# A change to a kernel

A Trainium2 kernel in Tile. Each change is traced through the code before it is run; then its result is given, and at the end why.

## The inputs

From the reference program:

~~~python
D_MODEL = 2048
BATCH = 1
SEQ = 256
DEPTH = 2
N_HEADS = 8
HEAD_DIM = 128
ATTN_W = N_HEADS * HEAD_DIM
CONV_CH = D_MODEL // 2
CONV_K = 31
FFN_HIDDEN = ((8 * D_MODEL // 3 + 255) // 256) * 256
PLE_DIM = 256
Q_BLOCK = 128
EPS = 1e-6
IN_COLS = 2 * CONV_CH + 3 * ATTN_W + N_HEADS + 2 * D_MODEL
NEG_INF = -1e30
kernel_name = "hybrid_conformer_fox_gated_trunk"
_drawn_inputs = setup_inputs
def setup_inputs(seed: int = 0) -> dict:
    key = jax.random.key(seed)
    ks = jax.random.split(key, 20)
    f32 = jnp.float32
    def w(k, shape, fan_in):
        return jax.random.normal(k, shape, f32) * (fan_in ** -0.5)
    def gain(k, shape):
        return 1.0 + 0.02 * jax.random.normal(k, shape, f32)
    return {
        "x": jax.random.normal(ks[0], (BATCH, SEQ, D_MODEL), f32),
        "p": jax.random.normal(ks[1], (DEPTH, BATCH, SEQ, PLE_DIM), f32),
        "norm_mix_g": gain(ks[2], (DEPTH, D_MODEL)),
        "w_in": w(ks[3], (DEPTH, D_MODEL, IN_COLS), D_MODEL),
        "b_forget": 2.0 + 0.1 * jax.random.normal(ks[4], (DEPTH, N_HEADS), f32),
        "conv_w": w(ks[5], (DEPTH, CONV_K, CONV_CH), CONV_K),
        "conv_b": 0.02 * jax.random.normal(ks[6], (DEPTH, CONV_CH), f32),
        "conv_ln_g": gain(ks[7], (DEPTH, CONV_CH)),
        "conv_ln_b": 0.02 * jax.random.normal(ks[8], (DEPTH, CONV_CH), f32),
        "w_conv_out": w(ks[9], (DEPTH, CONV_CH, D_MODEL), CONV_CH),
        "w_attn_out": w(ks[10], (DEPTH, ATTN_W, D_MODEL), ATTN_W),
        "w_out": w(ks[11], (DEPTH, D_MODEL, D_MODEL), D_MODEL),
        "norm_ffn_g": gain(ks[12], (DEPTH, D_MODEL)),
        "w_gate_up": w(ks[13], (DEPTH, D_MODEL, 2 * FFN_HIDDEN), D_MODEL),
        "w_down": w(ks[14], (DEPTH, FFN_HIDDEN, D_MODEL), FFN_HIDDEN),
        "norm_ple_g": gain(ks[15], (DEPTH, D_MODEL)),
        "w_ple_gate": w(ks[16], (DEPTH, D_MODEL, D_MODEL), D_MODEL),
        "w_ple_proj": w(ks[17], (DEPTH, PLE_DIM, D_MODEL), PLE_DIM),
        "final_g": gain(ks[18], (D_MODEL,)),
    }
def setup_inputs(seed=0):
    import zlib
    import numpy as np
    out = dict(_drawn_inputs(seed))
    spreads = {}
    factors = {'norm_mix_g': 4.308,
     'b_forget': 3.949,
     'conv_b': 3.081,
     'conv_ln_g': 5.787,
     'conv_ln_b': 6.8,
     'norm_ffn_g': 3.315,
     'norm_ple_g': 8.0,
     'final_g': 2.844}
    for name, (base, spread) in spreads.items():
        noise = np.random.default_rng([zlib.crc32(name.encode()), seed]).standard_normal(out[name].shape)
        drawn = base * np.exp(spread * noise) if base else spread * noise
        out[name] = __import__('jax').numpy.asarray(drawn.astype(out[name].dtype))
    for name, factor in factors.items():
        out[name] = (out[name] * factor).astype(out[name].dtype)
    return out
~~~

## The kernel

This version passes the check below.

~~~python
import math
from collections import deque
from contextlib import ExitStack
import concourse.bass as bass
import concourse.tile as tile
from concourse import mybir
from concourse._compat import with_exitstack
from concourse.masks import make_identity
F32 = mybir.dt.float32
F32R = mybir.dt.float32r
AF = mybir.ActivationFunctionType
ALU = mybir.AluOpType
AX = mybir.AxisListType
P = 128
D = 2048
S = 256
L = 2
H = 8
HD = 128
CH = 1024
CK = 31
FF = 5632
EPS = 1e-6
NEG = -1e30
KD = D // P
KC = CH // P
N4 = D // 512
NV = 3 * KD + KC * CK + 3 * KC
FFN_PARTS = (3, 4, 4)
PAIRS = 28
WARM = 14
RAWS = 8
FAST = (2, 1)
CONV = 7
PAUSE = 2 * CONV, lambda: None
GLU, VALUE, KEY, QUERY, GATE_A, GATE_B = (0, 2), (4, 5), (6, 8), (7, 9), 10, 14
@with_exitstack
def trunk(ctx, tc, xT, xR, pT, wI, wF, wC, wA, wOut, wGU, wD, wPG, wPP, vec, bF, gF, out):
    nc = tc.nc
    pool = lambda name, bufs, **kw: ctx.enter_context(tc.tile_pool(name=name, bufs=bufs, **kw))
    const = pool("const", 1)
    pairs = pool("pairs", PAIRS)
    raws = pool("raws", RAWS)
    whs = pool("whs", 5)
    wls = pool("wls", 5)
    tmps = pool("tmps", 4)
    keep = pool("keep", 2)
    pmm = pool("pmm", 2, space=bass.MemoryType.PSUM)
    pms = pool("pms", 4, space=bass.MemoryType.PSUM)
    act, dve, pe = nc.scalar, nc.vector, nc.tensor
    uid = iter(range(1 << 30))
    def pair(dtype=F32):
        return pairs.tile([P, 2, 512], dtype, tag="pair", name=f"pair{next(uid)}")
    def tmp():
        return tmps.tile([P, 512], F32, tag="tmp", name=f"tmp{next(uid)}")
    def small(n=2):
        return keep.tile([P, 16], F32, tag="small", name=f"small{next(uid)}", bufs=8)[:, :n]
    def bank_mm():
        return pmm.tile([P, 2, 512], F32, tag="mm", name=f"mm{next(uid)}")
    def bank_ms():
        return pms.tile([P, 512], F32, tag="ms", name=f"ms{next(uid)}")
    turns = deque()
    tasks = deque()
    background = deque()
    credit = [0]
    def run():
        for _ in range(len(turns)):
            turns.popleft()()
        if tasks:
            tasks.popleft()()
    def fill(n):
        credit[0] += n
        while background and credit[0] > 0:
            cost, op = background.popleft()
            credit[0] -= cost
            op()
        if not background:
            credit[0] = 0
    xt = const.tile([P, 2, D], F32, tag="xt", name="xt")
    vecs = const.tile([P, L * NV], F32, tag="vecs", name="vecs")
    bfs = const.tile([P, L, H], F32, tag="bfs", name="bfs")
    ident = const.tile([P, P], F32, tag="ident", name="ident")
    make_identity(nc, ident)
    ones = const.tile([P, P], F32, tag="ones", name="ones")
    nc.gpsimd.memset(ones, 1.0)
    inv_c = const.tile([P, 1], F32, tag="inv_c", name="inv_c")
    nc.gpsimd.memset(inv_c, 1.0 / CH)
    mean_c = const.tile([P, P], F32, tag="mean_c", name="mean_c")
    nc.gpsimd.memset(mean_c, 1.0 / CH)
    mhalf = const.tile([P, 2], F32, tag="mhalf", name="mhalf")
    nc.gpsimd.memset(mhalf, -0.5)
    upper = const.tile([P, S], F32, tag="upper", name="upper")
    nc.gpsimd.memset(upper, 1.0)
    nc.gpsimd.affine_select(
        out=upper[:, :P], in_=upper[:, :P], compare_op=ALU.is_ge, fill=0.0, base=0,
        pattern=[[1, P]], channel_multiplier=-1,
    )
    cmask = const.tile([P, S], F32, tag="cmask", name="cmask")
    nc.gpsimd.memset(cmask, 0.0)
    nc.gpsimd.affine_select(
        out=cmask[:, P:], in_=cmask[:, P:], compare_op=ALU.is_ge, fill=NEG, base=0,
        pattern=[[-1, P]], channel_multiplier=1,
    )
    nident = const.tile([P, P], F32R, tag="nident", name="nident")
    lf = const.tile([P, 2, P], F32, tag="lf", name="lf")
    nc.gpsimd.memset(lf, 0.0)
    def fetch(src):
        raw = raws.tile([P, 2, 512], F32, tag="raw", name=f"raw{next(uid)}")
        nc.sync.dma_start(raw.rearrange("p k n -> p (k n)"), src)
        return raw
    def split(raw):
        h = whs.tile([P, 2, 512], F32R, tag="wh", name=f"wh{next(uid)}")
        l = wls.tile([P, 2, 512], F32R, tag="wl", name=f"wl{next(uid)}")
        act.activation(h, raw, AF.Copy)
        dve.tensor_tensor(l, raw, h.bitcast(F32), op=ALU.subtract)
        recent[0] = h
        return h, l
    recent = [None]
    def fetch_first(src):
        parts = []
        keep = tc.keep_in_program_order
        for half in range(2):
            raw = raws.tile([P, 2, 512], F32, tag="raw", name=f"raw{next(uid)}")
            h = whs.tile([P, 2, 512], F32R, tag="wh", name=f"wh{next(uid)}")
            l = wls.tile([P, 2, 512], F32R, tag="wl", name=f"wl{next(uid)}")
            c = half * 1024
            if half == 0:
                for k in range(2):
                    nc.scalar.dma_start(raw[:, k, :], src[:, k * 512 : (k + 1) * 512])
                warm()
                load_x(0, 2, 4)
            else:
                nc.sync.dma_start(raw.rearrange("p k n -> p (k n)"), src[:, c : c + 1024])
            for k in range(2):
                keep(act.activation(h[:, k, :], raw[:, k, :], AF.Copy))
                keep(dve.tensor_tensor(l[:, k, :], raw[:, k, :], h[:, k, :].bitcast(F32), op=ALU.subtract))
                take(0, 2 * half + k, 2 * half + k + 1, keep)
            parts.append((h, l))
        return parts
    class Sum:
        def __init__(self, n, bank):
            self.n, self.left, self.bank = n, n, bank
        @property
        def t(self):
            return self.bank()
        def add(self, xh, xl, wh, wl):
            start = self.left == self.n
            self.left -= 1
            pe.matmul(self.t, lhsT=xh, rhs=wh, start=start, stop=False)
            pe.matmul(self.t, lhsT=xh, rhs=wl, start=False, stop=False)
            pe.matmul(self.t, lhsT=xl, rhs=wh, start=False, stop=self.left == 0)
    def once(make):
        made = []
        def get():
            if not made:
                made.append(make())
            return made[0]
        return get
    def sums_of_blocks(n1, n2=None):
        t = once(bank_mm)
        return t, Sum(n1, lambda: t()[:, 0, :]), Sum(n1 if n2 is None else n2, lambda: t()[:, 1, :])
    def plain(sums, xs, k0, parts, blocks=range(2)):
        h, l = parts
        for kk in range(2):
            for b in blocks:
                xh, xl = xs[k0 + kk]
                sums[b].add(xh(b), xl(b), h[:, kk, :], l[:, kk, :])
    def await_x(xs, ks):
        while not all(k in xs for k in ks):
            assert turns or tasks
            run()
    def chunk(groups, xs, first=False):
        n = sum(len(ks) for _, ks in groups)
        if n == 2:
            sums = [Sum(n, once(bank_ms)) for _ in range(2)]
        else:
            t, *sums = sums_of_blocks(n)
        for src, ks in groups:
            if first:
                parts = fetch_first(src)
                first = False
            else:
                parts = [split(fetch(src[:, o * 512 : (o + 2) * 512])) for o in range(0, len(ks), 2)]
            await_x(xs, ks)
            for j, p in enumerate(parts):
                plain(sums, xs, ks[2 * j], p)
            run()
            fill(CONV)
        return t() if n > 2 else [b.t for b in sums]
    def fast_chunks(fast, w1, w2, xs, ks, first, by_block=None):
        nf, nk = 2 * len(fast), 4 * len(ks)
        p1, q5, q6, q7 = (Sum(nf, once(bank_ms)) for _ in range(4))
        c1, c11, c12 = sums_of_blocks(nf + nk)
        c2, c21, c22 = sums_of_blocks(nf + nk, nk)
        if by_block is not None:
            c22 = Sum(nk, once(bank_ms))
        left = deque()
        for w, sums in ((w1, (c11, c12)), (w2, (c21, c22))):
            for g, k0 in enumerate(ks):
                for half in range(2):
                    left.append((w[len(fast) + g][:, half * 1024 : (half + 1) * 1024], sums, k0 + 2 * half))
        state = dict(quiet=True)
        def go(n=1):
            for _ in range(n):
                src, sums, k0 = left.popleft()
                parts = split(fetch(src))
                await_x(xs, (k0, k0 + 1))
                plain(sums, xs, k0, parts)
                if not state["quiet"]:
                    fill(CONV // 2 + len(left) % 2)
                    run()
        def product(to, operand, raw):
            h, l = split(raw)
            xh, xl = operand
            for kk in range(2):
                to.add(xh(kk), xl(kk), h[:, kk, :], l[:, kk, :])
        add = lambda o, a, b: dve.tensor_tensor(o, a, b, op=ALU.add)
        sub = lambda o, a, b: dve.tensor_tensor(o, a, b, op=ALU.subtract)
        u1, u2 = pair(), pair()
        for g, f in enumerate(fast):
            a11, sm = fetch(w1[g][:, :1024]), fetch(w2[g][:, :1024])
            nc.gpsimd.dma_start(sm.rearrange("p k n -> p (k n)"), w1[g][:, :1024], accum_op=ALU.add)
            a22, a12 = fetch(w2[g][:, 1024:]), fetch(w1[g][:, 1024:])
            product(p1, f(B11), a11)
            product(c21, f(N4X), a22)
            go()
            product(c11, f(B21), a12)
            if len(left) > 2 * len(ks):
                go()
            if nk == 8 and len(fast) == 1:
                run()
            product(q7, f(T3), sm)
            add(sm, sm, a22)
            product(q6, f(T2), sm)
            sub(a11, sm, a11)
            product(q5, f(M1), a11)
            add(a12, a12, sm)
            product(c12, f(B22), a12)
        act.activation(u1[:, 0, :], p1.t, AF.Copy)
        sub(u1[:, 1, :], u1[:, 0, :], q6.t)
        add(u2[:, 0, :], u1[:, 1, :], q7.t)
        add(u1[:, 1, :], u1[:, 1, :], q5.t)
        add(u2[:, 1, :], u2[:, 0, :], q5.t)
        state["quiet"] = False
        go(len(left) - 2 * len(ks))
        add(u1, u1, c1())
        first(u1)
        if by_block is None:
            go(len(left))
            sub(u2, c2(), u2)
            return u2
        go(len(left) - 4)
        held = [(split(fetch(src)), k0) for src, _, k0 in left]
        for b, c in enumerate((c21, c22)):
            for parts, k0 in held:
                plain([c, c], xs, k0, parts, [b])
            sub(u2[:, b, :], c.t, u2[:, b, :])
            by_block(b, u2)
    def by_four(w, n=N4):
        return [(w[g], range(4 * g, 4 * g + 4)) for g in range(n)]
    def halves(o, src, scale=None, done=lambda op: op):
        hi, lo = o[..., :S], o[..., S:]
        if scale is None:
            act.activation(hi, src, AF.Copy)
            dve.tensor_tensor(lo, src, hi.bitcast(F32), op=ALU.subtract)
        else:
            done(act.activation(hi, src, AF.Copy, scale=scale))
            done(dve.scalar_tensor_tensor(lo, src, scale, hi.bitcast(F32), op0=ALU.mult, op1=ALU.subtract))
    def turned(src):
        for half in range(2):
            pt = bank_ms()
            for kk in range(2):
                for b in range(2):
                    c = (2 * half + kk) * P
                    pe.transpose(pt[:, kk * S + b * P : kk * S + (b + 1) * P], src(b)[:, c : c + P], ident)
            yield half, pt.rearrange("p (k s) -> p k s", k=2)
    def by_blocks(o):
        return (lambda b: o[:, b * P : (b + 1) * P]), (lambda b: o[:, S + b * P : S + (b + 1) * P])
    B11, B12, B21, B22, M1, T2, T3, N4X = range(8)
    class Fast:
        def __init__(self):
            self.f = None
        def take(self, half, pt, gains=None):
            src = pt.rearrange("p k (b s) -> p b k s", b=2)
            if half == 0:
                self.f = [pair().rearrange("p a (n k s) -> p (a n) k s", n=2, k=2) for _ in range(2)]
            to = self.f[0][:, 2 * half : 2 * half + 2]
            if gains is None:
                act.activation(to, src, AF.Copy)
            else:
                for kk in range(2):
                    act.activation(to[:, :, kk, :], src[:, :, kk, :], AF.Copy, scale=gains[kk])
            if half == 1:
                self.make()
        def make(self):
            f = lambda n: self.f[n // 4][:, n % 4]
            sub = lambda o, a, b, op: dve.tensor_tensor(f(o), f(a), f(b), op=op)
            sub(M1, B11, B12, ALU.subtract)
            sub(T2, M1, B22, ALU.add)
            sub(T3, B22, B12, ALU.subtract)
            sub(N4X, B21, T2, ALU.subtract)
            self.h, self.l = [], []
            for t in self.f:
                h, l = (pair(F32R).rearrange("p a b -> p (a b)") for _ in range(2))
                t = t.rearrange("p n k s -> p (n k s)")
                act.activation(h, t, AF.Copy)
                dve.tensor_tensor(l, t, h.bitcast(F32), op=ALU.subtract)
                self.h.append(h.rearrange("p (n k s) -> p n k s", n=4, k=2))
                self.l.append(l.rearrange("p (n k s) -> p n k s", n=4, k=2))
            self.f = None
        def __call__(self, which):
            h, l = self.h[which // 4][:, which % 4], self.l[which // 4][:, which % 4]
            return (lambda kk: h[:, kk, :]), (lambda kk: l[:, kk, :])
        def column_tiles(self):
            for k in range(4):
                j, kk = divmod(k, 2)
                yield (
                    lambda b, j=j, kk=kk: self.h[0][:, 2 * j + b, kk, :],
                    lambda b, j=j, kk=kk: self.l[0][:, 2 * j + b, kk, :],
                )
        def both(self):
            for k in range(4):
                j, kk = divmod(k, 2)
                yield self.h[0][:, 2 * j : 2 * j + 2, kk, :], self.l[0][:, 2 * j : 2 * j + 2, kk, :]
    def operand(xs, k0, src, fast=None):
        for half, pt in turned(src):
            if fast is not None:
                fast.take(half, pt)
                continue
            o = pair(F32R)
            halves(o, pt)
            for kk in range(2):
                xs[k0 + 2 * half + kk] = by_blocks(o[:, kk, :])
        if fast is not None:
            xs.update(zip(range(k0, k0 + 4), fast.column_tiles()))
    class Norm:
        def __init__(self, gcol, fast=0):
            self.gcol, self.xs, self.tiles = gcol, {}, {}
            self.fast = [Fast() for _ in range(fast)]
            self.ss = small(8)
        def gain(self, k):
            return vecs[:, self.gcol + k : self.gcol + k + 1]
        def squares(self, n, blocks=range(2)):
            for b in blocks:
                act.activation(
                    tmp(), xt[:, b, n * 512 : (n + 1) * 512], AF.Square,
                    accum_out=self.ss[:, b * 4 + n : b * 4 + n + 1],
                )
        def turn(self, n):
            for half, pt in turned(lambda b: xt[:, b, n * 512 : (n + 1) * 512]):
                if n < len(self.fast):
                    self.fast[n].take(half, pt, [self.gain(4 * n + 2 * half + kk) for kk in range(2)])
                    if half == 1:
                        self.xs.update(zip(range(4 * n, 4 * n + 4), self.fast[n].column_tiles()))
                    continue
                o = pair(F32R)
                for kk in range(2):
                    k = 4 * n + 2 * half + kk
                    halves(o[:, kk, :], pt[:, kk, :], self.gain(k))
                    self.tiles[k] = o[:, kk, :]
                    self.xs[k] = by_blocks(self.tiles[k])
        def finish(self, blocks=2, b=0):
            if b == 0:
                self.rt = keep.tile([P, 2], F32, tag="rt", name=f"rt{next(uid)}", bufs=3)
            ms = small(blocks)
            ss = self.ss[:, 4 * b : 4 * (b + blocks)]
            dve.tensor_reduce(ms, ss.rearrange("p (b n) -> p b n", b=blocks), axis=AX.X, op=ALU.add)
            dve.tensor_scalar(ms, ms, 1.0 / D, EPS, op0=ALU.mult, op1=ALU.add)
            nc.gpsimd.tensor_tensor(self.rt[:, b : b + blocks], ms, mhalf[:, :blocks], op=ALU.pow)
        def r(self, b):
            return self.rt[:, b : b + 1]
    def advance(norm, n):
        norm.squares(n)
        turns.append(lambda: norm.turn(n))
        if n == N4 - 1:
            norm.finish()
    def rstd_c(q):
        ps = [bank_ms() for _ in range(2)]
        ms = small()
        for b in range(2):
            pe.matmul(ps[b][:, :1], lhsT=q[:, b * P : (b + 1) * P], rhs=inv_c, start=True, stop=True)
        for b in range(2):
            dve.tensor_scalar(ms[:, b : b + 1], ps[b][:, :1], EPS, None, op0=ALU.add)
        rt = small()
        nc.gpsimd.tensor_tensor(rt, ms, mhalf, op=ALU.pow)
        ps2 = bank_ms()
        dg = tmp()
        dve.tensor_scalar(dg[:, :P], ident, rt[:, 0:1], None, op0=ALU.mult)
        act.activation(dg[:, P:S], ident, AF.Copy, scale=rt[:, 1:2])
        pe.matmul(ps2[:, :S], lhsT=ones, rhs=dg[:, :S], start=True, stop=True)
        rb = keep.tile([P, S], F32, tag="lsum", name=f"rb{next(uid)}", bufs=1)
        act.activation(rb, ps2[:, :S], AF.Copy)
        return rb
    norm = Norm(0)
    xin = [pair() for _ in range(4)]
    def load_x(q, lo=0, hi=4):
        nc.sync.dma_start(
            xin[q].rearrange("p a b -> p (a b)")[:, lo * S : hi * S],
            xT[:, 4 * q + lo : 4 * q + hi, :].rearrange("p k s -> p (k s)"),
        )
    def take(q, lo=0, hi=4, done=lambda op: op):
        for k in range(lo, hi):
            if k % 2 == 0:
                o = pair(F32R)
                norm.tiles[4 * q + k], norm.tiles[4 * q + k + 1] = o[:, 0, :], o[:, 1, :]
            norm.xs[4 * q + k] = by_blocks(norm.tiles[4 * q + k])
            halves(
                norm.tiles[4 * q + k], xin[q].rearrange("p a b -> p (a b)")[:, k * S : (k + 1) * S],
                norm.gain(4 * q + k), done,
            )
    nc.sync.dma_start(vecs[:, :KD], vec[:, :KD])
    load_x(0, 0, 2)
    def warm():
        act.activation(small(), ones[:, :2], AF.Copy)
        t = bank_ms()
        for _ in range(WARM):
            pe.matmul(t[:, :P], lhsT=ones, rhs=ones, start=True, stop=True)
    def early():
        norm.fast = [Fast() for _ in range(2)]
        for q, f in enumerate(norm.fast):
            for j in range(2):
                f.take(
                    j, xin[q][:, j, :].rearrange("p (k s) -> p k s", k=2),
                    [norm.gain(4 * q + 2 * j + kk) for kk in range(2)],
                )
            norm.xs.update(zip(range(4 * q, 4 * q + 4), f.column_tiles()))
    def rest(q):
        def go():
            take(q)
            load_x(q + 1) if q < 3 else None
            turns.append(rest(q + 1) if q < 3 else lambda: late(0))
        return go
    def late(b):
        if b < 2:
            act.activation(xt[:, b, :1], recent[0][:, 0, :1], AF.Copy)
            nc.sync.dma_start(xt[:, b, :], xR[:, b, :])
            turns.append(lambda: late(b + 1))
            return
        nc.sync.dma_start(vecs[:, KD:], vec[:, KD:])
        nc.sync.dma_start(bfs, bF.rearrange("l h -> (l h)").partition_broadcast(P))
        for n in range(N4):
            norm.squares(n)
        norm.finish()
        turns.append(early)
    for i in range(L):
        base = i * NV
        g_ffn, g_ple, c_w = base + KD, base + 2 * KD, base + 3 * KD
        c_b = c_w + KC * CK
        c_lg, c_lb = c_b + KC, c_b + 2 * KC
        col = lambda n: vecs[:, n : n + 1]
        def project(c, first=False):
            return chunk(by_four(wI[i, c]), norm.xs, first)
        u, cv = [], []
        def conv_ops(cs):
            for j in range(CK):
                for c in cs:
                    def op(c=c, j=j):
                        w = col(c_w + c * CK + j)
                        if j == 0:
                            dve.tensor_scalar(
                                cv[c], u[c][:, :S], w, col(c_b + c), op0=ALU.mult, op1=ALU.add
                            )
                        else:
                            dve.scalar_tensor_tensor(
                                cv[c], u[c][:, j : j + S], w, cv[c], op0=ALU.mult, op1=ALU.add,
                            )
                    yield 1, op
        def conv_in(hh, us):
            for half, pt in turned(lambda b: us[:, b, :]):
                for kk in range(2):
                    c = len(u)
                    uc = pairs.tile([P, 2, 512], F32, tag="pair", name=f"pair{next(uid)}") if c % 3 == 0 else None
                    if uc is not None:
                        conv_in.tile = uc.rearrange("p a b -> p (a b)")
                    uc = conv_in.tile[:, (c % 3) * 320 : (c % 3) * 320 + CK - 1 + S]
                    nc.gpsimd.memset(uc[:, : CK - 1], 0.0)
                    act.activation(uc[:, CK - 1 :], pt[:, kk, :], AF.Copy)
                    u.append(uc)
                    if c % 4 == 0:
                        conv_in.out = pair()
                    cv.append(conv_in.out[:, (c % 4) // 2, (c % 2) * S : (c % 2 + 1) * S])
                c = len(u)
                background.extend(conv_ops([c - 2, c - 1]))
        for hh in range(2):
            first = i == 0 and hh == 0
            if first:
                turns.append(lambda: (load_x(1), turns.append(rest(1))))
            pa = project(GLU[hh], first)
            at, gt = pair(), pair()
            act.activation(at, pa, AF.Copy)
            pg = project(GLU[hh] + 1)
            for b in range(2):
                act.activation(gt[:, b, :], pg[:, b, :], AF.Sigmoid, scale=norm.r(b))
                dve.scalar_tensor_tensor(
                    at[:, b, :], at[:, b, :], norm.r(b), gt[:, b, :], op0=ALU.mult, op1=ALU.mult
                )
            turns.append(lambda hh=hh, at=at: conv_in(hh, at))
        wf = tmps.tile([P, KD, H], F32, tag="tmp", name=f"wf{next(uid)}")
        nc.sync.dma_start(wf, wF[i].rearrange("p (k h) -> p k h", h=H))
        wfc = tmps.tile([P, KD, 2, H], F32R, tag="tmp", name=f"wfc{next(uid)}")
        act.activation(wfc[:, :, 0, :], wf, AF.Copy)
        dve.tensor_tensor(wfc[:, :, 1, :], wf, wfc[:, :, 0, :].bitcast(F32), op=ALU.subtract)
        fls = tmp()
        chs = keep.tile([P, 512], F32R, tag="chs", name=f"chs{next(uid)}", bufs=1)
        ct = keep.tile([P, 16], F32, tag="ct", name=f"ct{next(uid)}", bufs=1)
        def logits():
            pf = bank_ms()
            lhsT = lambda k: wfc[:, k].rearrange("p a h -> p (a h)")
            for k in range(8, KD):
                pe.matmul(pf[:16, :], lhsT=lhsT(k), rhs=norm.tiles[k], start=(k == 8), stop=False)
            for k, (hi, lo) in enumerate(part for f in norm.fast for part in f.both()):
                pe.matmul(pf[:16, :S], lhsT=lhsT(k), rhs=hi, start=False, stop=False)
                pe.matmul(pf[:16, S:], lhsT=lhsT(k), rhs=lo, start=False, stop=(k == 7))
            act.activation(fls[:16, :], pf[:16, :], AF.Copy)
        def log_forget():
            pf = bank_ms()
            for b in range(2):
                for n in range(2):
                    c = b * 32 + n * 16
                    pe.transpose(
                        pf[:, c : c + 16], fls[:16, n * S + b * P : n * S + (b + 1) * P], ident[:16, :16]
                    )
            fl = small(16)
            dve.tensor_reduce(
                fl.rearrange("p (b h) -> p b h", h=H),
                pf[:, :64].rearrange("p (b m h) -> p b h m", b=2, h=H), axis=AX.X, op=ALU.add,
            )
            for b in range(2):
                dve.scalar_tensor_tensor(
                    fl[:, b * H : (b + 1) * H], fl[:, b * H : (b + 1) * H], norm.r(b), bfs[:, i, :],
                    op0=ALU.mult, op1=ALU.add,
                )
            ab = small(16)
            dve.tensor_scalar(ab, fl, -1.0, None, op0=ALU.mult)
            dve.tensor_tensor(ab, ab, fl, op=ALU.min)
            e = small(16)
            act.activation(e, ab, AF.Exp)
            z = small(16)
            dve.tensor_scalar(z, e, 2.0, None, op0=ALU.add)
            dve.reciprocal(z, z)
            dve.tensor_tensor(z, z, e, op=ALU.mult)
            z2 = small(16)
            dve.tensor_tensor(z2, z, z, op=ALU.mult)
            s = small(16)
            dve.tensor_scalar(s, z2, 1.0 / 17, 1.0 / 15, op0=ALU.mult, op1=ALU.add)
            for m in range(13, 0, -2):
                dve.tensor_tensor(s, s, z2, op=ALU.mult)
                dve.tensor_scalar(s, s, 1.0 / m, None, op0=ALU.add)
            dve.tensor_tensor(s, s, z, op=ALU.mult)
            dve.tensor_scalar(fl, fl, 0.0, None, op0=ALU.min)
            for b in range(2):
                sl = slice(b * H, (b + 1) * H)
                dve.scalar_tensor_tensor(lf[:, b, :H], s[:, sl], -2.0, fl[:, sl], op0=ALU.mult, op1=ALU.add)
        def running_sums():
            pc = bank_ms()
            pe.matmul(pc[:, :S], lhsT=lf[:, 0, :], rhs=upper, start=True, stop=False)
            pe.matmul(pc[:, P:S], lhsT=lf[:, 1, :], rhs=upper[:, :P], start=False, stop=True)
            halves(chs, pc[:, :S])
            pt0 = bank_ms()
            pe.matmul(pt0[:, :H], lhsT=upper[:, :P], rhs=lf[:, 0, :H], start=True, stop=True)
            act.activation(ct[:, :H], pt0[:, :H], AF.Copy)
            pt1 = bank_ms()
            pe.matmul(pt1[:, :H], lhsT=upper[:, P:], rhs=lf[:, 0, :H], start=True, stop=False)
            pe.matmul(pt1[:, :H], lhsT=upper[:, :P], rhs=lf[:, 1, :H], start=False, stop=True)
            act.activation(ct[:, H:], pt1[:, :H], AF.Copy)
        tasks.extend([logits, log_forget, *[lambda: None] * 3, running_sums])
        v = []
        for gq in range(2):
            pv_ = project(VALUE[gq])
            t = pair()
            for b in range(2):
                act.activation(t[:, b, :], pv_[:, b, :], AF.Copy, scale=norm.r(b))
            v.append(t)
        if i == 0:
            act.activation(nident, ident, AF.Copy, scale=-1.0)
        rq = keep.tile([P, 2], F32, tag="rq", name=f"rq{next(uid)}", bufs=1)
        dve.tensor_scalar(rq, norm.rt, 1.0 / math.sqrt(HD), None, op0=ALU.mult)
        kT, qT = {}, {}
        o_att = {}
        o_pairs = {}
        def by_column(c, to, h0, r):
            pp = project(c)
            t = pair()
            for b in range(2):
                act.activation(t[:, b, :], pp[:, b, :], AF.Copy, scale=r[:, b : b + 1])
            def turn():
                for half, pt in turned(lambda b: t[:, b, :]):
                    if half == 0:
                        turn.o = pair()
                    act.activation(turn.o[:, half, :], pt.rearrange("p k s -> p (k s)"), AF.Copy)
                    for kk in range(2):
                        to[h0 + 2 * half + kk] = turn.o[:, half, kk * S : (kk + 1) * S]
            turns.append(turn)
        def scores(hd):
            st = {}
            def sc():
                q, kt = qT[hd], kT[hd]
                st["p"] = tmp()
                for b in range(2):
                    n = (b + 1) * P
                    ps = bank_ms()
                    pe.matmul(ps[:, :n], lhsT=q[:, b * P : n], rhs=kt[:, :n], start=True, stop=False)
                    row = nident[:, hd : hd + 1].to_broadcast([P, P])
                    pe.matmul(ps[:, :n], lhsT=row, rhs=chs[:, S : S + n], start=False, stop=False)
                    pe.matmul(ps[:, :n], lhsT=row, rhs=chs[:, :n], start=False, stop=True)
                    t = st["p"][:, b * P : b * P + n]
                    dve.scalar_tensor_tensor(
                        t, ps[:, :n], ct[:, b * H + hd : b * H + hd + 1],
                        cmask[:, S - n :], op0=ALU.add, op1=ALU.add,
                    )
                    nm = small(3)
                    dve.tensor_reduce(nm[:, 0:1], t, axis=AX.X, op=ALU.max, negate=True)
                    act.activation(t, t, AF.Exp, bias=nm[:, 0:1], accum_out=nm[:, 1:2])
                    dve.reciprocal(nm[:, 2:3], nm[:, 1:2])
                    dve.tensor_scalar(t, t, nm[:, 2:3], None, op0=ALU.mult)
            def tr():
                pr = st["p"]
                pt = bank_ms()
                for n in range(3):
                    pe.transpose(pt[:, n * P : (n + 1) * P], pr[:, n * P : (n + 1) * P], ident)
                tt = tmp()
                act.activation(tt[:, : S + P], pt[:, : S + P], AF.Copy)
                st["t"] = tt
            def pv():
                tt = st["t"]
                po = bank_ms()
                vh = v[hd // 4]
                hs = slice((hd % 4) * HD, (hd % 4 + 1) * HD)
                pe.matmul(po[:, :S], lhsT=vh[:, 0, hs], rhs=tt[:, :S], start=True, stop=False)
                pe.matmul(po[:, P:S], lhsT=vh[:, 1, hs], rhs=tt[:, S : S + P], start=False, stop=True)
                if hd % 2 == 0:
                    o_pairs[hd // 2] = pair(F32R)
                o = o_pairs[hd // 2][:, hd % 2, :]
                halves(o, po[:, :S])
                o_att[hd] = by_blocks(o)
            return sc, tr, pv
        def attend(h0):
            heads = [scores(h0 + n) for n in range(4)]
            for n in range(4 + 2):
                if n >= 2:
                    tasks.append(heads[n - 2][2])
                if 1 <= n <= 4:
                    tasks.append(heads[n - 1][1])
                if n < 4:
                    tasks.append(heads[n][0])
        for hh in range(2):
            by_column(KEY[hh], kT, 4 * hh, norm.rt)
            by_column(QUERY[hh], qT, 4 * hh, rq)
            turns.append(lambda hh=hh: attend(4 * hh))
        o_conv = {}
        def conv_norm():
            sm = tmp()
            yield 1, lambda: dve.tensor_tensor(sm[:, :S], cv[0], cv[1], op=ALU.add)
            for c in range(2, KC):
                yield 1, lambda c=c: dve.tensor_tensor(sm[:, :S], sm[:, :S], cv[c], op=ALU.add)
            yield PAUSE
            ps = bank_ms()
            sq = keep.tile([P, S], F32, tag="lsum", name=f"lsum{next(uid)}", bufs=1)
            def center(c):
                if c == 0:
                    pe.matmul(ps[:, :S], lhsT=mean_c, rhs=sm[:, :S], start=True, stop=True)
                dve.scalar_tensor_tensor(cv[c], ps[:, :S], -1.0, cv[c], op0=ALU.mult, op1=ALU.add)
                if c == 0:
                    act.activation(sq, cv[c], AF.Square)
                else:
                    t = tmp()[:, :S]
                    act.activation(t, cv[c], AF.Square)
                    dve.tensor_tensor(sq, sq, t, op=ALU.add)
            for c in range(KC):
                yield 2, lambda c=c: center(c)
            r = {}
            def stat():
                r["rb"] = rstd_c(sq)
            yield PAUSE
            yield 6, stat
            def finish(c):
                t = cv[c]
                dve.tensor_tensor(t, t, r["rb"], op=ALU.mult)
                z = tmp()[:, :S]
                act.activation(z, t, AF.Sigmoid, scale=col(c_lg + c), bias=col(c_lb + c))
                dve.tensor_scalar(t, t, col(c_lg + c), col(c_lb + c), op0=ALU.mult, op1=ALU.add)
                dve.tensor_tensor(t, t, z, op=ALU.mult)
                if c % 2 == 0:
                    r["o"] = pair(F32R)
                o = r["o"][:, c % 2, :]
                halves(o, t)
                o_conv[c] = by_blocks(o)
            for c in range(KC):
                yield 4, lambda c=c: finish(c)
        def lazy(gen):
            it = gen()
            def step():
                f = next(it, None)
                if f is not None:
                    credit[0] -= f[0]
                    f[1]()
                    background.appendleft((0, step))
            return 0, step
        background.append(lazy(conv_norm))
        def sigmoids(c, nf):
            ts = []
            def gate(t):
                for b in range(2):
                    act.activation(t[:, b, :], t[:, b, :], AF.Sigmoid, scale=norm.r(b))
                ts.append(t)
            gate(fast_chunks(norm.fast[:nf], wI[i, c], wI[i, c + 1], norm.xs, range(4 * nf, KD, 4), gate))
            return ts
        def gated_by(t, pp):
            dve.tensor_tensor(t, t, pp, op=ALU.mult)
        y_att = sigmoids(GATE_B, 1) + sigmoids(GATE_B + 2, 1)
        while tasks:
            run()
        for n in range(N4):
            gated_by(y_att[n], chunk(by_four(wA[i, n], 2), o_att))
        merged = {}
        fast_merged = {0: Fast(), 3: Fast()}
        for n in range(N4):
            if n % 2 == 0:
                gate_a = sigmoids(GATE_A + n, 2)
            if n == 0:
                while background:
                    fill(9)
            t = gate_a[n % 2]
            gated_by(t, chunk(by_four(wC[i, n], 2), o_conv))
            dve.tensor_tensor(t, t, y_att[n], op=ALU.add)
            turns.append(
                lambda n=n, t=t: operand(merged, 4 * n, lambda b: t[:, b, :], fast_merged.get(n))
            )
        def residual(n, acc):
            xc = xt[:, :, n * 512 : (n + 1) * 512]
            dve.tensor_tensor(xc, xc, acc, op=ALU.add)
        norm = Norm(g_ffn, fast=max(FAST))
        def onto_x(norm, n):
            def go(y):
                residual(n, y)
                if norm is not None:
                    advance(norm, n)
            return go
        for n in range(0, N4, 2):
            by = (0, 1, 2, 3) if n == 0 else (0, 3, 1, 2)
            onto_x(norm, n + 1)(
                fast_chunks(
                    [fast_merged[g] for g in by[: 1 + n // 2]], *([wOut[i, m][g] for g in by] for m in (n, n + 1)),
                    merged, [4 * g for g in by[1 + n // 2 :]], onto_x(norm, n),
                )
            )
        after = Norm(g_ple, fast=1)
        c0 = 0
        for part, nch in enumerate(FFN_PARTS):
            hid = {}
            fast_hid = [Fast() for _ in range(nch - 2)]
            for c in range(c0, c0 + nch):
                w1, w2 = wGU[i, 2 * c], wGU[i, 2 * c + 1]
                o = pair() if c == 0 else None
                def gate(g):
                    nonlocal o
                    if o is None:
                        o = g
                    for b in range(2):
                        act.activation(o[:, b, :], g[:, b, :], AF.Silu, scale=norm.r(b))
                if c == 0:
                    gate(chunk(by_four(w1), norm.xs))
                    up = chunk(by_four(w2), norm.xs)
                else:
                    nf = FAST[c % len(FAST)]
                    up = fast_chunks(norm.fast[:nf], w1, w2, norm.xs, range(4 * nf, KD, 4), gate)
                for b in range(2):
                    dve.scalar_tensor_tensor(
                        o[:, b, :], up[:, b, :], norm.r(b), o[:, b, :], op0=ALU.mult, op1=ALU.mult
                    )
                turns.append(
                    lambda c=c, o=o, hid=hid, fast=fast_hid[c - c0] if c - c0 < len(fast_hid) else None:
                    operand(hid, 4 * c, lambda b: o[:, b, :], fast)
                )
            for n in range(0, N4, 2):
                await_x(hid, (4 * c0,))
                on = after if part == len(FFN_PARTS) - 1 else None
                nf = 1 if n == 0 else len(fast_hid)
                onto_x(on, n + 1)(
                    fast_chunks(
                        fast_hid[:nf], wD[i, n][c0 : c0 + nch], wD[i, n + 1][c0 : c0 + nch], hid,
                        range(4 * (c0 + nf), 4 * (c0 + nch), 4), onto_x(on, n),
                    )
                )
            c0 += nch
            if part == len(FFN_PARTS) - 2:
                pin = tmp().rearrange("p (k s) -> p k s", k=2)
                nc.sync.dma_start(pin, pT[i])
                po = pair(F32R)
                halves(po, pin)
                ps = {k: by_blocks(po[:, k, :]) for k in range(2)}
        norm = after
        last = i == L - 1
        if last:
            gb = [pair().rearrange("p a b -> p (a b)") for _ in range(2)]
            for n in range(2):
                nc.sync.dma_start(gb[n], gF[n * 1024 : (n + 1) * 1024].partition_broadcast(P))
        after = Norm(0 if last else (i + 1) * NV, fast=0 if last else 2)
        e = []
        def embed(n, y, blocks):
            xc = xt[:, blocks, n * 512 : (n + 1) * 512]
            for b in range(2)[blocks]:
                act.activation(y[:, b, :], y[:, b, :], AF.Sigmoid, scale=norm.r(b))
            y = y[:, blocks, :]
            dve.tensor_tensor(y, y, e[n][:, blocks, :], op=ALU.mult)
            dve.tensor_tensor(xc, xc, y, op=ALU.add)
            for b in range(2)[blocks]:
                if last:
                    after.squares(n, [b])
                    if n == N4 - 1:
                        after.finish(1, b)
                    xb = xt[:, b, n * 512 : (n + 1) * 512]
                    dve.tensor_tensor(xb, xb, gb[n // 2][:, (n % 2) * 512 : (n % 2 + 1) * 512], op=ALU.mult)
        def embedded(n):
            def go(y):
                embed(n, y, slice(0, 2))
                if not last:
                    advance(after, n)
            return go
        def end(b, y):
            embed(N4 - 1, y, slice(b, b + 1))
            for o in range(0, D, 512):
                xc = xt[:, b, o : o + 512]
                if o % 1024 == 0:
                    dve.tensor_scalar(xc, xc, after.r(b), None, op0=ALU.mult)
                    nc.sync.dma_start(out[:, b, o : o + 512], xc)
                else:
                    act.activation(xc, xc, AF.Copy, scale=after.r(b))
                    nc.scalar.dma_start(out[:, b, o : o + 512], xc)
        for n in range(0, N4, 2):
            for m in range(2):
                e.append(pair())
                for b, t in enumerate(chunk([(wPP[i, n + m], range(2))], ps)):
                    act.activation(e[n + m][:, b, :], t, AF.Copy)
            ending = last and n == N4 - 2
            y = fast_chunks(
                norm.fast, wPG[i, n], wPG[i, n + 1], norm.xs, (4, 8, 12), embedded(n),
                by_block=end if ending else None,
            )
            if not ending:
                embedded(n + 1)(y)
        norm = after
def kernel(**inputs):
    import numpy as np
    import concourse.bacc as bacc
    from concourse.bass_utils import run_bass_kernel_spmd
    a = {k: np.asarray(v) for k, v in inputs.items()}
    def chunks(w):
        kk, n = w.shape
        return w.reshape(kk // 512, 4, P, n // 512, 512).transpose(3, 0, 2, 1, 4).reshape(n // 512, kk // 512, P, 2048)
    def cols(v):
        return v.reshape(-1, P).T
    wI, wF, wC, wA, wOut, wGU, wD, wPG, wPP, vec = ([] for _ in range(10))
    for i in range(L):
        w = a["w_in"][i]
        c = lambda lo: chunks(w[:, lo : lo + 512])[0]
        wI.append(np.stack(
            [c(lo) for lo in (0, 1024, 512, 1536, 4096, 4608, 3072, 2048, 3584, 2560)]
            + [c(5128 + 512 * n) for n in range(8)]
        ))
        wF.append(w[:, 5120:5128].reshape(KD, P, H).transpose(1, 0, 2).reshape(P, KD * H))
        wC.append(chunks(a["w_conv_out"][i]))
        wA.append(chunks(a["w_attn_out"][i]))
        wOut.append(chunks(a["w_out"][i]))
        gu = chunks(a["w_gate_up"][i])
        wGU.append(np.stack([gu[: FF // 512], gu[FF // 512 :]], 1).reshape(gu.shape))
        wD.append(chunks(a["w_down"][i]))
        wPG.append(chunks(a["w_ple_gate"][i]))
        wPP.append(a["w_ple_proj"][i].reshape(2, P, N4, 512).transpose(2, 1, 0, 3).reshape(N4, P, 1024))
        vec += [cols(a["norm_mix_g"][i]), cols(a["norm_ffn_g"][i]), cols(a["norm_ple_g"][i])]
        vec.append(a["conv_w"][i].reshape(CK, KC, P).transpose(2, 1, 0).reshape(P, KC * CK))
        vec += [cols(a["conv_b"][i]), cols(a["conv_ln_g"][i]), cols(a["conv_ln_b"][i])]
    x = a["x"].reshape(S, D)
    arrays = {
        "xT": x.reshape(S, KD, P).transpose(2, 1, 0),
        "xR": x.reshape(2, P, D).transpose(1, 0, 2),
        "pT": a["p"].reshape(L, S, 2, P).transpose(0, 3, 2, 1),
        "wI": np.stack(wI), "wF": np.stack(wF), "wC": np.stack(wC), "wA": np.stack(wA),
        "wOut": np.stack(wOut), "wGU": np.stack(wGU), "wD": np.stack(wD),
        "wPG": np.stack(wPG), "wPP": np.stack(wPP),
        "vec": np.concatenate(vec, 1), "bF": a["b_forget"], "gF": a["final_g"],
    }
    arrays = {f"in_{k}_dram": np.ascontiguousarray(v) for k, v in arrays.items()}
    nc = bacc.Bacc("TRN2", target_bir_lowering=False, num_devices=1, dynamic_dma_scratch_size=4096)
    args = [
        nc.dram_tensor(k, v.shape, mybir.dt.from_np(v.dtype), kind="ExternalInput").ap()
        for k, v in arrays.items()
    ]
    args.append(nc.dram_tensor("out_0_dram", (P, 2, D), F32, kind="ExternalOutput").ap())
    with tile.TileContext(nc) as tc:
        trunk(tc, *args)
    r = run_bass_kernel_spmd(nc, [arrays], core_ids=[0])
    got = r.results[0]["out_0_dram"]
    return np.ascontiguousarray(got.transpose(1, 0, 2).reshape(1, S, D))
~~~

## The check

Each version is built for the chip and then run in the instruction-level simulator with its race detector on. The run must end, and the outputs must be finite and agree with the reference within bounds. A version can fail by a data race, a semaphore race, a deadlock, NaN or inf, wrong values, a read of memory that it has not written, or a refusal by the build. The simulator fills memory that was never written with NaN and refuses most reads of bytes that still belong to an earlier tile. Tile gives a tile its slot at its first write; tiles of one tag take their slots in the order in which the code first writes them, while other ready work may be reordered; a deadlock over slots is found when the kernel is built.

## Change 1, to the kernel above

~~~diff
--- before.py
+++ after.py
@@ -775,7 +775,7 @@
             for n in range(0, N4, 2):
                 await_x(hid, (4 * c0,))
                 on = after if part == len(FFN_PARTS) - 1 else None
-                nf = 1 if n == 0 else len(fast_hid)
+                nf = len(fast_hid)
                 onto_x(on, n + 1)(
                     fast_chunks(
                         fast_hid[:nf], wD[i, n][c0 : c0 + nch], wD[i, n + 1][c0 : c0 + nch], hid,
~~~

### Trace

1. The diff has one hunk. `nf = 1 if n == 0 else len(fast_hid)` becomes `nf = len(fast_hid)`. It alters the first down-projection call (n = 0) of each FFN part: the length of `fast`, the range `ks`, the slices of `wD`, the counts of the `Sum` objects, and the point where pending `turns` run. The tags touched are "ms" (4 PSUM banks), "mm" (2), "pair" (28), "raw", "wh" and "wl".

2. Which parts change? `fast_hid` has `nch - 2` entries and `FFN_PARTS = (3, 4, 4)`, so it has 1, 2 and 2. Part 0 keeps nf = 1. Parts 1 and 2 go from fast = 1, ks of 3 groups, to fast = 2, ks of 2 groups. For part 1, c0 = 3, so ks = range(20, 28, 4) = 20, 24.

3. Do the accumulation counts still agree? nf inside `fast_chunks` is 4 and nk is 8. c11 gets 2 adds from `product(c11, f(B21), a12)` on each of 2 trips, plus 2 from each of 4 `go` steps: 12 = nf + nk. p1 gets 2 × 2 = 4. c22 has n2 = nk = 8, from 4 steps of 2. Every start and stop falls in place. This closes.

4. Are the weights and operands matched? `w[len(fast) + g]` takes wD groups c0+2 and c0+3 with k0 = 20 and 24, and `w1[g]` takes c0 and c0+1 with `fast_hid[0]` and `[1]`. The values pair correctly. Turns are FIFO, so `fast_hid[1].h` exists once turn c0+1 has run. That happens during the next chunk's unquiet `go`, whose last line is `run()`.

5. Which turns are pending at entry? The turn for c = 6 is appended after the last gate/up `fast_chunks`. Turns 3, 4 and 5 ran inside later calls. `await_x(hid, (4 * c0,))` finds key 12 present and runs nothing. So turn 6, which makes hid[24..27], is still queued.

6. Trip g = 0, `left` holding 8 entries: k0 = 20, 22, 24, 26 for w1, then the same for w2. `product(p1, f(B11), a11)` takes the first "ms" bank. `go()` consumes k0 = 20, and 7 > 4 lets a second `go()` consume 22; both keys exist, so there is no `run`. `state["quiet"]` is true, so `go` does not run turns by itself. The line `if nk == 8 and len(fast) == 1:` fails on len(fast) = 2, so its `run()` is skipped. Then q7, q6 and q5 are first written. All four banks of `pms = pool("pms", 4, ...)` now hold open sums.

7. Trip g = 1: p1 gets its last adds, then `go()` pops k0 = 24. `await_x(xs, (24, 25))` finds them absent and calls `run()`, which executes turn 6: `operand(hid, 24, ..., None)`. Its `turned` asks `pt = bank_ms()`, a fifth "ms" tile, and transposes into it.

8. Can a bank free first by reordering? The earliest reader that finishes a sum is `act.activation(u1[:, 0, :], p1.t, AF.Copy)`, later in the code. Its input p1 is complete by then, so reordering might seem to lift it ahead of the transposes. But u1 is a "pair" tile whose first write is this activation; `u1, u2 = pair(), pair()` gives no slot. Turn 6 writes `o = pair(F32R)` through `halves(o, pt)` earlier in code order, and tiles of one tag are first written in that order. So u1 waits for o, o waits for pt, pt waits for a bank, and the bank waits for u1's write.

9. Do q6, q7 or q5 release otherwise? `sub(u1[:, 1, :], u1[:, 0, :], q6.t)`, `add(u2[:, 0, :], u1[:, 1, :], q7.t)` and the two q5 reads all follow u1's activation. Besides, the g = 1 adds to q7, q6 and q5 follow `plain` in `go`, which itself reads hid[24]. No bank frees; 28 pair slots do not matter, because the order blocks and not the number. The cycle closes.

10. Does the previous form avoid this? With nf = 1 in part 1, the single trip's `go`s use k0 = 16 and 18, already present, and turn 6 runs only after the `u1`/`u2` reads set quiet to False. Part 0 has len(fast) = 1 and nk = 8, so its `run()` fires with only p1 open, leaving three banks. The n = 2 call with nf = 2 finds all of hid turned. Only the new n = 0 call of parts 1 and 2 is caught.

11. Remaining places: "mm" holds c1 and c2 only, within 2. No operand changes dtype or memory, and no new accessor escapes Tile's dependencies, so races are not suggested.

12. Weighing: values and counts are right, but the slot cycle of steps 7 to 9 is met on every schedule, in layer 0, part 1, n = 0. The forecast is a deadlock over "ms" slots found when the kernel is built.

Verdict before the run: it deadlocks (chance of passing: 4 in 100).

### Result

The version deadlocked.

~~~text
DeadlockException: Deadlock detected!
Tile ms1606_8261 (needed by I-8262, InstMatmult from kernel.py::275) is waiting for a slot of tag 'ms' of pool 'pms' (bufs=4); all of that tag's slots are held by ms1571_8115, ms1586_8184, ms1589_8196, ms1592_8208.
Tile wh1633_8423 (needed by I-8425, InstActivation from kernel.py::114) is waiting for a slot of tag 'wh' of pool 'whs' (bufs=5); all of that tag's slots are held by wh1604_8257, wh1610_8289, wh1613_8301, wh1621_8350, wh1630_8405.
Tile raw1668_8569 (needed by I-8570, InstDMACopy from kernel.py::109) is waiting for a slot of tag 'raw' of pool 'raws' (bufs=8); all of that tag's slots are held by raw1632_8421, raw1637_8443, raw1638_8445, raw1639_8448, raw1640_8450, raw1647_8474, raw1653_8503, raw1667_8567.
If the tiles on a line above must be live at the same time, raise bufs= for their tag or give some of them another tag.
  line 890, in kernel: with tile.TileContext(nc) as tc:
~~~

## Trying a fix

Steps 5 to 9 found it. ms1606_8261 is the transpose tile of turn 6, reached from `await_x(xs, (24, 25))`; ms1571, ms1586, ms1589 and ms1592 are p1, q7, q6 and q5. The queued turn must run before these sums open, so the caller's `await_x` should name every key of the part.

~~~diff
--- before.py
+++ after.py
@@ -774,5 +774,5 @@
                 )
             for n in range(0, N4, 2):
-                await_x(hid, (4 * c0,))
+                await_x(hid, range(4 * c0, 4 * (c0 + nch)))
                 on = after if part == len(FFN_PARTS) - 1 else None
                 nf = len(fast_hid)
~~~

The last group is transposed while no sum of the down projection holds an "ms" bank, so trip g = 1 finds keys 24 and 25. The wh and raw waits should go with it. In parts 1 and 2 the n = 2 calls already run with two fast groups and all of hid present. In part 1 the pairs come to 12 for norm, 12 for hid and 2 for u1 and u2, within 28. The remaining risk is rounding in the wider fast product. Chance of passing: 88 in 100.

The patched version passed the check.

The run confirms that turning every group before the call removes the fault; the patched version was not run on a chip. The patch cures it and keeps two fast groups; in code order the last turn now comes before the first products. Part 0 did not need the earlier turn. The cause cites steps 5 to 9 whole, but in step 9 "follow `plain` in `go`" is no bar: those adds were ready and could be reordered.

## Why change 1 failed

By the stated check, tiles of one tag are first written in code order. The readers that free the four "ms" banks begin with the first write of `u1` in "pair", behind the queued turn's own pair tile, and that turn needs an "ms" bank. With `nf = 1` at n = 0, the quiet steps of a four-group part needed turned groups only, so the turn came after those readers.

On a chip. The build stops while the instructions are being ordered, so no program exists and nothing reaches a chip.

The trace in hindsight. The forecast was right. Steps 6 to 8 decided it: four open "ms" sums, a fifth tile from the turn, and `u1` held back by "pair" order.

Step 9 has a false support: "the g = 1 adds to q7, q6 and q5 follow `plain` in `go`" as a bar to their finishing. Their weight tiles count to wh1615, wh1617 and wh1619; the message shows later wh1621 and wh1630 holding slots and not those three, and tiles of one tag are first written in code order, so they had already been used and released. The banks stay held because every reader is the first write of `u1` or follows it.

The result settles that the place is not in the last part: the uids leave no room for `squares` tiles before raw1632. Part 2 was not seen failing by itself, but the patched version turns its last group early too, and passed.

To carry over. When a change makes queued work run at another point of a call, check whether that work needs a slot of a tag whose slots are all held there, as the turn needs an "ms" bank, and whether the reads that free those slots wait for a tile that is first written after one of the queued work's own tiles of the same tag.
